# A change to a kernel

A Trainium2 kernel in raw Bass. Each change is traced through the code before it is run; then its result is given, and at the end why.

## The inputs

From the reference program:

~~~python
D_MODEL = 1024
BATCH = 1
SEQ = 256
DEPTH = 2
CTX_LEN = 256
GRID_W = 64
CHUNK = 64
CONV_W = 5
EPS = 1e-6
SSD_HEAD_DIM = 64
SSD_INNER = D_MODEL
SSD_HEADS = SSD_INNER // SSD_HEAD_DIM
SSD_GROUPS = 2
SSD_STATE = 128
SSD_CONV_DIM = SSD_INNER + 2 * SSD_GROUPS * SSD_STATE
GLA_HEADS = 4
GLA_KEY = D_MODEL // 2
GLA_VAL = D_MODEL
GLA_DK = GLA_KEY // GLA_HEADS
GLA_DV = GLA_VAL // GLA_HEADS
GLA_GATE_RANK = 16
GLA_GATE_NORM = 16.0
GDN_DK = 128
GDN_DV = 128
GDN_QK_HEADS = D_MODEL // GDN_DK
GDN_V_HEADS = 2 * GDN_QK_HEADS
GDN_KEY = GDN_QK_HEADS * GDN_DK
GDN_VAL = GDN_V_HEADS * GDN_DV
GDN_CONV_DIM = 2 * GDN_KEY + GDN_VAL
D_FF = ((8 * D_MODEL + 3 * 256 - 1) // (3 * 256)) * 256
EV_SPLITS = (SSD_INNER, SSD_CONV_DIM, SSD_HEADS, SSD_HEADS,
             GLA_KEY, GLA_KEY, GLA_VAL, GLA_VAL, GLA_GATE_RANK, GLA_GATE_RANK)
EV_IN = sum(EV_SPLITS)
EV_OUT = SSD_INNER + GLA_VAL
OD_IN = sum(OD_SPLITS)
OD_OUT = GDN_VAL
~~~

The reference program's inputs, by name, type and shape:

~~~text
x: float32 [1, 256, 1024]
c: float32 [1, 1024]
ctx: float32 [1, 256, 1024]
c_ctx: float32 [1024]
mod_w: float32 [2, 1024, 6144]
mod_b: float32 [2, 6144]
norm_mix: float32 [2, 1024]
norm_ffn: float32 [2, 1024]
ffn_w1: float32 [2, 1024, 2816]
ffn_w3: float32 [2, 1024, 2816]
ffn_w2: float32 [2, 2816, 1024]
ev_w_in: float32 [1, 1024, 5696]
ssd_conv_w: float32 [1, 5, 1536]
ssd_conv_b: float32 [1, 1536]
ssd_dt_bias: float32 [1, 2, 16]
ssd_a_log: float32 [1, 2, 16]
ssd_d: float32 [1, 16]
ssd_norm: float32 [1, 1024]
gla_gate_w: float32 [1, 2, 16, 512]
gla_gate_b: float32 [1, 2, 512]
gla_norm: float32 [1, 256]
ev_w_out: float32 [1, 2048, 1024]
od_w_in: float32 [1, 1024, 6208]
gdn_conv_w: float32 [1, 5, 4096]
gdn_dt_bias: float32 [1, 2, 16]
gdn_a_log: float32 [1, 2, 16]
gdn_norm: float32 [1, 128]
od_w_out: float32 [1, 2048, 1024]
final_norm: float32 [1024]
~~~

## The kernel

This version passes the check below. Parts that the changes do not touch are left out, as marked.

~~~python
from contextlib import ExitStack
import numpy as np
import concourse.bass as bass
from concourse import mybir
P = 128
F32 = mybir.dt.float32
ALU = mybir.AluOpType
ACT = mybir.ActivationFunctionType
AX_X = mybir.AxisListType.X
D = 1024
KC = D // P
CTX = 256
LAT = 256
T = CTX + LAT
TT = T // P
GRID_W = 64
ROWS = LAT // GRID_W
# ... lines 18 to 20 left out
D_FF = ((8 * D + 3 * 256 - 1) // (3 * 256)) * 256
FC = D_FF // P
# ... lines 23 to 35 left out
CB = 256
RING = 3
# ... lines 38 to 45 left out
    at = 0
# ... lines 47 to 57 left out
LOG_EXP, SILU = 6, 18
# ... lines 59 to 112 left out
MOD_FIRST = 4
LATE = 12 - MOD_FIRST
FIRST = 2 * MOD_FIRST
# ... lines 116 to 119 left out
           ("r0", 0): (12,), ("r0", 1): (13,), ("r0", 2): (14,), ("r0", 3): (15,)}
# ... lines 121 to 128 stand in the diff
        self.stages = {}
# ... lines 130 to 134 left out
        self.down = {}
    def block(self, stage, cols, kc, outs_end, group_of=None):
        if outs_end == "z":
            self.n_z += 2
            release = ("z", self.n_z)
        elif outs_end in ("up", "down"):
            release = (outs_end, group_of)
        elif outs_end is None:
            self.n_rows += 1
            release = ("rows", self.n_rows)
        elif outs_end:
            self.n_out += outs_end
            release = ("done", self.n_out)
        else:
            self.n_used += 1
            release = ("used", self.n_used)
        self.blocks.append((cols, kc, release))
        return len(self.blocks) - 1
    def stage(self, name, pieces):
        groups = []
        for parts, outs in pieces:
            first = self.n_out
            ids = [self.block(name, cols, kc, outs if i == len(parts) - 1 else 0)
                   for i, (cols, kc) in enumerate(parts)]
            groups.append((ids, first))
        self.stages[name] = groups
def make_plan():
    p = Plan()
# ... lines 163 to 173 stand in the diff
            p.stage(name, [([(CB, KC)], 2)])
            groups += p.stages[name]
            for half in LATE_AT.get((name, g), ()):
                p.late.append(p.block("late", 2 * CB, KC // 2, None if half % 2 else 0))
        p.stages[name] = groups
# ... lines 179 to 195 left out
def pack_weights(w):
# ... lines 197 to 199 left out
        part = mat[r0:r0 + kc * P, c0:c0 + cols].reshape(kc, P, cols).transpose(1, 0, 2)
# ... lines 201 to 219 left out
    def tail(i, w_out):
        wide(w_out, 0, D // CB, (KC, KC))
        for j in range(FC):
            tile_of = slice(j * P, (j + 1) * P)
# ... lines 224 to 230 stand in the diff
    ev, od = w["ev_w_in"][0], w["od_w_in"][0]
    mod(0, MOD_FIRST)
    with_late("xbc", ev, EV["xbc"], XBC_T // 2)
    put(np.concatenate([ev[:, EV["gl"]:EV["gl"] + 32], ev[:, EV["dt"]:EV["dt"] + 32]], 1), 0, KC, 0, 64)
    for half in LATE_AT["small0", 0]:
# ... lines 236 to 255 left out
    parts = {"c": c2, "norm_mix": col(w["norm_mix"]), "norm_ffn": col(w["norm_ffn"]),
             "final": col(w["final_norm"]), "mod_b": col(w["mod_b"]),
             "conv_w0": conv(w["ssd_conv_w"][0]), "conv_b0": col(w["ssd_conv_b"][0]),
             "conv_w1": conv(w["gdn_conv_w"][0]), "ssd_norm": col(w["ssd_norm"][0]),
             "gla_norm": col(w["gla_norm"][0]), "gdn_norm": col(w["gdn_norm"][0])}
# ... lines 261 to 270 left out
def backbone(nc, x_in, w_in, cols_in, rows_in, gate_in, const_in, out):
    plan = make_plan()
    ctx = ExitStack()
    with ctx:
        def sb(name, shape):
            name += "_sb"
            return ctx.enter_context(nc.sbuf_tensor(name, shape, F32))
        def sem(name):
            return ctx.enter_context(nc.semaphore(name))
        xT = sb("xT", [P, KC, T])
# ... lines 281 to 285 left out
        mod = sb("mod", [P, 2, 48, 2])
# ... lines 287 to 294 left out
        arena = sb("arena", [P, 20480])
        extra = sb("extra", [P, 3072])
        psum = ctx.enter_context(nc.psum_tensor("psum", [P, 8, 512], F32))
# ... lines 298 to 303 left out
        def area(where, start, *dims):
            n = int(np.prod(dims))
            a = where[:, start:start + n]
            assert start + n <= where.shape[1], (start, dims)
            names = "abcd"[:len(dims)]
            if len(dims) == 1:
                return a
            kw = {names[i]: dims[i] for i in range(len(dims) - 1)}
            return a.rearrange(f"p ({' '.join(names)}) -> p {' '.join(names)}", **kw)
# ... lines 313 to 329 left out
        hidden = area(arena, 0, FC, T)
        gate_act = ws[:, 0:T]
        mixT = area(arena, 0, 16, T)
        sides = area(arena, FC * T, 4, 4, CTX)
        first_copy, second_copy, fourth_copy, gate_near, gate_far, up_near, up_far = (ws[:, 512 + CTX * n:512 + CTX * (n + 1)] for n in range(7))
        weight_sums = area(ws, 2304, 2, 4, 4 * P)
        hidden_sums = [area(where, at, HALF_FC, CTX) for where, at in ((extra, 0), (arena, FC * T + 4 * KC // 2 * CTX), (ws, 6400))]
        UP_COPIES = (first_copy, second_copy, fourth_copy)
# ... lines 338 to 343 stand in the diff
        bT = area(arena, 16384, SSD_G, T)
        cT = area(arena, 17408, SSD_G, T)
# ... lines 346 to 381 left out
        mixT1 = area(arena, 0, 16, LAT)
# ... lines 383 to 477 left out
        SEVEN_HOMES = {"up0": (sides, UP_SUMS, UP_COPIES), "qkv": (QKV_SIDES, QKV_SUMS, QKV_COPIES), "up1": (sides, UP_SUMS, UP_COPIES)}
        SEVEN_BANKS = {"up0": ((4, 6), 5, 7), "qkv": ((0, 2), 1, 3), "up1": ((4, 6), 5, 7)}
        LATENTS_ONLY = {"up0": 0, "qkv": 0, "up1": 1}
        UNITS = [(stage, j) for stage in SEVENS for j in range(*SEVENS[stage])]
        def unit_no(stage, j):
            return UNITS.index((stage, j))
# ... lines 484 to 486 left out
        def unit_sums(stage, j):
            return SEVEN_HOMES[stage][1][unit_no(stage, j) % 2]
        def unit_bank(stage, j):
# ... lines 490 to 506 stand in the diff
        def half_width(a, i):
            return a[:, 0:(2 - i) * P].rearrange("p (s l) -> p s l", l=P)
# ... lines 509 to 530 left out
        s_w = [sem(f"weights_ready{i}") for i in range(RING)]
        s_first = [sem(f"first_weights_ready{i}") for i in range(FIRST)]
        s_used = sem("weights_used")
        s_done = sem("gemm_done")
        s_drained = [sem(f"bank_drained{i}") for i in range(4)]
# ... lines 536 to 539 left out
        S = {n: sem(n) for n in """
            ab_ln ab_raw beta c_ready decay dt_ln dt_raw edge edge_sums eps_set final_ready gk
            gk_ln gk_raw gl_ready gla_att gla_exp gla_far gla_kdec gla_lv gla_masked gla_near gla_out
            gla_qk gla_scores gla_taken gla_zeroed h_ready hidden k_tok k_tok1 k_tr k_tr1 l2_ln l2_mul l2_rs
            l2_sq l2_sum merged gated_last mix_rs mix_transposed mixed banks_zeroed mod_columns mod_copied mod_rows mod_taken mod1_used rows_copied rows_spread rs scaled
            square square_used ssd_bc ssd_diag ssd_dt ssd_exp ssd_masked ssd_p ssd_pair ssd_r ssd_seg ssd_summed ssd_x ssd_y
# ... lines 546 to 552 left out
        G = {n: sem(f"gdn_{n}") for n in """
            dec seg exp kk mul mask r_init r_out z z_copied off inv diag
            ks r v_added x vs_taken vn_taken sd s s_scaled q q_scaled q_taken o o_taken
            """.split()}
# ... lines 557 to 576 left out
        U = {n: sem(f"up_{n}") for n in "products copies adds sums sides".split()}
        W = {n: sem(f"down_{n}") for n in "products sums paired copied added".split()}
        PRODUCT, COPY, ADD = up_counts()
        block = ctx.enter_context(nc.Block())
        def drained(eng, b):
            eng.wait_ge(s_drained[b % 4], b // 4 + 1)
        def in_order(eng, steps):
            counts = {}
            def own(ins, s):
                counts[id(s)] = counts.get(id(s), 0) + 1
                eng.wait_ge(s, counts[id(s)])
            def link(ins):
                own(ins.then_inc(steps, 1), steps)
            return link, own
        def out_of(stage, g, f=0):
            return plan.stages[stage][g][1] + f
        CONVS = {"xbc": dict(tiles=XBC_T, n_tr=10, q_tiles=0, w="conv_w0"),
                 "qkv": dict(tiles=32, n_tr=32, q_tiles=8, w="conv_w1")}
# ... lines 595 to 604 left out
        def seg(s):
            return slice(s * CTX, s * CTX + LAT)
# ... lines 607 to 620 stand in the diff
            sp.dma_start(const[:, NCONST - 1:NCONST, :], consts[:, NCONST - 1:NCONST, :]).then_inc(s_in, 16)
            for n, (ncol, kc, release) in enumerate(plan.blocks):
                if n == plan.stages["ff0"][0][0][0]:
                    sp.wait_ge(S["gla_taken"], 16)
# ... lines 625 to 641 left out
                if n >= FIRST + RING:
                    kind, value = plan.blocks[n - RING][2]
                    if kind == "rows" and value > LATE:
# ... lines 645 to 651 stand in the diff
            sp.wait_ge(s_out, 16)
        @block.tensor
        def _(pe):
            def mm(o, l, r, start=True, stop=True, **kw):
                return nc.tensor.matmul(o, l, r, start=start, stop=stop, **kw)
# ... lines 657 to 702 left out
            def gemm(stage, g, src, total, lo=0, meanwhile=None):
                ids, first = plan.stages[stage][g]
                at = 0
                for i, n in enumerate(ids):
                    ncol, kc, _ = plan.blocks[n]
                    w = slot(n, ncol, kc)
                    block_ready(n)
                    for f in range(2):
                        b = first + f
                        if i == 0:
                            bank_free(b)
                        for c in range(kc):
                            last = mm(psum[:, b % 4, lo:T], w[:, c, f * P:(f + 1) * P], src(at + c),
                                      start=(at + c == 0), stop=(at + c == total - 1))
                        if i == len(ids) - 1:
                            last.then_inc(s_done, 1)
                        if f == 0:
                            between(stage, g)
                    if i < len(ids) - 1:
                        last.then_inc(s_used, 1)
                        if meanwhile:
                            meanwhile()
                    at += kc
# ... lines 726 to 823 left out
            def keep_clock(n):
                for _ in range(n):
                    mm(psum[:, 7, :], ones, cms("ident", 4).rearrange("p a b -> p (a b)"))
            def norm_total(tag):
                lo = NORMS[tag][2] * CTX
                pe.wait_ge(S["square_used"], NORM_AT[tag][0] * KC + KC - 3)
                mm(psum[:, 5, lo:T], ones, wide[:, 2, lo:T], start=True, stop=False).then_inc(S["square_used"], 1)
                for c in (KC - 2, KC - 1):
                    pe.wait_ge(S["square"], NORM_AT[tag][0] * KC + c + 1)
                    mm(psum[:, 5, lo:T], ones, wide[:, c % 2, lo:T], start=False, stop=(c == KC - 1)).then_inc(S["square_used"], 1)
            def norm_sum(tag, c):
# ... lines 835 to 846 stand in the diff
                first, end = SEVENS.get(stage, (info["tiles"] // 2,) * 2)
# ... lines 848 to 872 left out
                for t in (info["tiles"] - 2, info["tiles"] - 1):
# ... lines 874 to 1141 left out
            def key_rows(h):
# ... lines 1143 to 1145 left out
                    pe.wait_ge(S["k_tok1"], h - 1)
# ... lines 1147 to 1185 stand in the diff
            def sevens(stage, after=None):
                first, end = SEVENS[stage]
                i = LATENTS_ONLY[stage]
                spread, far_bank, near_bank = SEVEN_HOMES[stage][0], *SEVEN_BANKS[stage][1:]
                def product(bank, weights, tokens, start=True):
                    for c in range(4):
                        last = mm(half_width(psum[:, bank, :], i), weights(c), tokens(c), start=start and c == 0, stop=c == 3,
                                  skip_group_check=not start)
                    return last
                def raw_tokens(k, u):
                    return lambda c: token_halves(hT[:, 4 * k + c, i * CTX:T], i)[u]
                def side(n):
                    return lambda c: half_width(spread[:, n, c, :], i)
                def raw_weights(j, m, k):
                    a = unit_weights(stage, j)[1]
                    return lambda c: a[:, k, c, m, :]
                def summed(j, n):
                    a = unit_sums(stage, j)[:, n - 1, :]
                    return lambda c: a[:, c * P:(c + 1) * P]
                def common(j):
                    return unit_bank(stage, j)
                def p1(j):
# ... lines 1208 to 1210 left out
                    product(common(j), raw_weights(j, 0, 0), raw_tokens(0, 0)).then_inc(U["products"], 1)
                def p2(j):
                    if j > first:
                        pe.wait_ge(U["adds"], ADD["near", stage, j - 1])
# ... lines 1215 to 1221 stand in the diff
                def p7(j):
                    if j > first:
                        pe.wait_ge(U["adds"], ADD["up_near", stage, j - 1])
                    product(far_bank, summed(j, 3), side(2)).then_inc(U["products"], 1)
# ... lines 1226 to 1248 left out
            def ffn(i):
                lo = i * CTX
                gemm_after(f"ff{i}", lambda c: hT[:, c, lo:T], lo, f"ffn{i}")
# ... lines 1252 to 1258 stand in the diff
                    n, t = item_no(b, nl), nl % 4
# ... lines 1260 to 1265 left out
                        pe.wait_ge(conv_sems["qkv"]["tr_taken"], 16)
# ... lines 1267 to 1487 left out
            def gla_transposes():
# ... lines 1489 to 1495 stand in the diff
            gdn()
            def gdn_transposes():
                transpose_heads(range(5, 8))
# ... lines 1499 to 1505 stand in the diff
            link, own = in_order(act, steps["act"])
            def f(o, i, func, **kw):
                return nc.scalar.activation(o, i, func, **kw)
            def load_tables(n):
                nc.scalar.add_instruction(mybir.InstLoadActFuncSet(name=nc.get_next_instruction_name(), ins=[], outs=[], act_func_set_id=n))
# ... lines 1511 to 1520 left out
            def mod1_copy(q, bank):
# ... lines 1522 to 1524 left out
                own(f(mod_piece, psum[:, bank, :], ACT.Copy).then_inc(S["mod_copied"], 1), S["mod_copied"])
            def norm(tag):
# ... lines 1527 to 1534 stand in the diff
                for c in range(KC):
                    tile_no = c
                    if tag in DOWN_OF:
# ... lines 1538 to 1546 stand in the diff
                    else:
                        act.wait_ge(S["square_used"], n * KC + max(c - 2, 0))
                    home = wide[:, 2 if c == 0 and tag != "mix0" else c % 2, lo:T]
                    own(f(home, xT[:, tile_no, lo:T], ACT.Square).then_inc(S["square"], 1), S["square"])
# ... lines 1551 to 1566 left out
                n_tiles = CONVS[stage]["tiles"]
# ... lines 1568 to 1785 left out
            def second_copied(stage, j):
# ... lines 1787 to 1789 left out
                copied(stage, j, SEVEN_HOMES[stage][2][1])
# ... lines 1791 to 1803 stand in the diff
# ... lines 1804 to 2009 left out
        def _(dve):
            link, own = in_order(dve, steps["dve"])
            V = nc.vector
            def tt(o, a, b, op):
                return V.tensor_tensor(o, a, b, op)
            def stt(o, a, sc, b, op0, op1):
                return V.scalar_tensor_tensor(out=o, in0=a, scalar=sc, in1=b, op0=op0, op1=op1)
# ... lines 2017 to 2083 left out
                first, end = SEVENS.get(stage, (info["tiles"] // 2,) * 2)
# ... lines 2085 to 2139 left out
                evac(info["tiles"] - 2)
                evac(info["tiles"] - 1)
# ... lines 2142 to 2215 left out
            def gla():
# ... lines 2217 to 2291 left out
                for h in range(GLA_H):
                    for j in range(TT):
                        o = o0[:, j, h * GLA_DV:(h + 1) * GLA_DV]
                        ins = stt(o, o, stat[:, j * 4 + h:j * 4 + h + 1], r0[:, j, h * GLA_DV:(h + 1) * GLA_DV], ALU.mult, ALU.mult)
                        if j == TT - 1:
# ... lines 2297 to 2317 stand in the diff
                halves_ = hT[:, :, lo:T].rearrange("p (k c) (s u l) -> p k u c s l", k=2, u=2, l=P)
                b11, b12, b21, b22 = (halves_[:, k, u] for k in range(2) for u in range(2))
                t1, t2, t3, t4 = (sides[:, n, :, 0:(2 - i) * P].rearrange("p c (s l) -> p c s l", l=P) for n in range(4))
                link(tt(t1, b12, b11, ALU.subtract))
# ... lines 2322 to 2328 stand in the diff
                s1, s2, s3, s4 = (unit_sums(stage, j)[:, m, :].rearrange("p (c n) -> p c n", n=P) for m in range(4))
                dve.wait_ge(s_w[(block - FIRST) % RING], 16 * ((block - FIRST) // RING + 1))
# ... lines 2331 to 2337 left out
            def up(i):
                stage, width = f"up{i}", slice(0, (2 - i) * P)
                for j in range(PLAIN[i], FC):
                    near, far = token_halves(hidden[:, j, i * CTX:T], i)
# ... lines 2342 to 2348 stand in the diff
                    dve.wait_ge(U["products"], PRODUCT["p7", stage, j])
                    dve.wait_ge(U["copies"], COPY["u4", stage, j])
                    own(tt(up_far[:, width], fourth_copy[:, width], psum[:, 5, width], ALU.add).then_inc(U["adds"], 1), U["adds"])
                    dve.wait_ge(U["copies"], COPY["far", stage, j])
                    own(tt(far, half_width(gate_far, i), half_width(up_far, i), ALU.mult).then_inc(U["adds"], 1), U["adds"])
                    dve.wait_ge(U["products"], PRODUCT["p4", stage, j])
# ... lines 2355 to 2382 stand in the diff
                (c11, c12), (c21, c22) = (token_halves(a[:, 0:T - i * CTX], i) for a in down_out)
# ... lines 2384 to 2412 stand in the diff
                added_weights(i, PLAIN[i])
                for t in range(PLAIN[i]):
                    drained(dve, out_of(f"ff{i}", t, 0))
                    b = out_of(f"ff{i}", t, 1)
                    dve.wait_ge(s_done, b + 1)
                    tt(hidden[:, t, lo:T], gate_act[:, lo:T], psum[:, b % 4, lo:T], ALU.mult).then_inc(s_drained[b % 4], 1)
# ... lines 2419 to 2425 stand in the diff
                    PB, first = product_bank(n)
# ... lines 2427 to 2558 left out
            link(stt(dt, dt, 0.0, tmp128, ALU.max, ALU.add))
# ... lines 2560 to 2566 stand in the diff
            b = out_of("small1", 0)
            dve.wait_ge(s_done, b + 1)
# ... lines 2569 to 2586 left out
            dve.wait_ge(S["beta"], 1)
# ... lines 2588 to 2594 stand in the diff
        @block.gpsimd
        def _(pool):
            link, own = in_order(pool, steps["pool"])
            G_ = nc.gpsimd
            def tt(o, a, b):
                return G_.tensor_tensor(o, a, b, ALU.mult)
# ... lines 2601 to 2677 left out
            def token_sums(stage, tag):
                pool.wait_ge(S["h_ready"], NORM_AT[tag][1] + KC * 2)
                halves_ = hT[:, :, :].rearrange("p (k c) (s u l) -> p k u c s l", k=2, u=2, l=P)
                b11, b12, b21, b22 = (halves_[:, k, u] for k in range(2) for u in range(2))
                t1, t2, t3, t4 = (SEVEN_HOMES[stage][0][:, n].rearrange("p c (s l) -> p c s l", l=P) for n in range(4))
                link(G_.tensor_tensor(t1, b12, b11, ALU.subtract))
# ... lines 2684 to 2690 stand in the diff
                    block, a = unit_weights(stage, j)
                    s1, s2, s3, s4 = (unit_sums(stage, j)[:, m, :].rearrange("p (c n) -> p c n", n=P) for m in range(4))
                    pool.wait_ge(s_w[(block - FIRST) % RING], 16 * ((block - FIRST) // RING + 1))
                    if j > first + 1:
                        pool.wait_ge(U["products"], PRODUCT["p4", stage, j - 2])
                    link(G_.tensor_tensor(s1, a[:, 0, :, 1, :], a[:, 1, :, 1, :], ALU.add))
                    link(G_.tensor_tensor(s2, s1, a[:, 0, :, 0, :], ALU.subtract))
# ... lines 2698 to 2703 stand in the diff
            added_weights("qkv")
            pool.wait_ge(S["beta_lanes"], 1)
            pool.wait_ge(s_masks, 16)
# ... lines 2707 to 2712 stand in the diff
# ... lines 2713 to 2715 left out
    xT = np.concatenate([w["ctx"][0], w["x"][0]]).T.reshape(KC, P, T).transpose(1, 0, 2).reshape(P, -1)
# ... lines 2717 to 2726 left out
~~~

## The check

Each version is built for the chip and then run in the instruction-level simulator with its race detector on. The run must end, and the outputs must be finite and agree with the reference within bounds. A version can fail by a data race, a semaphore race, a deadlock, NaN or inf, wrong values, a read of memory that it has not written, or a refusal by the build. The simulator fills memory that was never written with NaN and refuses most reads of bytes that still belong to an earlier tile.

## Change 1, to the kernel above

~~~diff
--- before.py
+++ after.py
@@ -121,8 +121,10 @@
 PLAIN = (1, 1)
 SEVENS = {"up0": (PLAIN[0], FC), "qkv": (4, 16), "up1": (PLAIN[1], FC)}
 HALF_FC = FC // 2
-DOWN_PAIRS = (4, 4, HALF_FC - 8)
-DOWN_BLOCKS = len(DOWN_PAIRS) * (D // CB)
+DOWN_PAIRS = {"out0": (4, 4), "dn0": (4, 4, HALF_FC - 8), "out1": (4, 4), "dn1": (4, 4, HALF_FC - 8)}
+DOWN_AT = {name: sum(len(DOWN_PAIRS[n]) for n in list(DOWN_PAIRS)[:k]) * (D // CB) for k, name in enumerate(DOWN_PAIRS)}
+PAIRED_AT = {"out0": 0, "dn0": 4, "out1": 4 + HALF_FC, "dn1": 8 + HALF_FC}
+SIDES_AT = {"out0": 0, "up0": 4, "qkv": 5, "out1": 6, "up1": 10}
 class Plan:
     def __init__(self):
         self.blocks = []
@@ -163,11 +165,14 @@
     def sevens(name):
         for j in range(*SEVENS[name]):
             p.seven[name, j] = p.block(name, CB, KC, "up", (name, j))
+    def downs(name):
+        pairs = DOWN_PAIRS[name]
+        p.down[name] = [p.block(name, CB, 2 * pairs[k % len(pairs)], "down", (name, k)) for k in range(len(pairs) * (D // CB))]
     def layer_tail(i):
-        p.stage(f"out{i}", [([(CB, KC), (CB, KC)], 2)] * (D // CB))
+        downs(f"out{i}")
         p.stage(f"ff{i}", [([(CB, KC)], 2)] * PLAIN[i])
         sevens(f"up{i}")
-        p.down[i] = [p.block("down", CB, 2 * n, "down", (i, g, k)) for g in range(D // CB) for k, n in enumerate(DOWN_PAIRS)]
+        downs(f"dn{i}")
     def with_late(name, n):
         groups = []
         for g in range(n):
@@ -224,7 +229,7 @@
             put(np.concatenate([w["ffn_w1"][i][:, tile_of], w["ffn_w3"][i][:, tile_of]], 1), 0, KC, 0, CB)
         for g in range(D // CB):
             at = 0
-            for n in DOWN_PAIRS:
+            for n in DOWN_PAIRS[f"dn{i}"]:
                 two = [w["ffn_w2"][i][r * P:(r + n) * P, g * CB:(g + 1) * CB] for r in (at, HALF_FC + at)]
                 put(np.concatenate(two), 0, 2 * n, 0, CB)
                 at += n
@@ -338,6 +343,9 @@
         UP_SUMS = [weight_sums[:, n] for n in range(2)]
         p1_copy, u2_sum, u3_sum, u4_sum = (ws[:, 512 + CTX * n:512 + CTX * (n + 1)] for n in range(4))
         down_out = [ws[:, at:at + T] for at in (0, 1536)]
+        OUT_SUMS = [[area(arena, at, 4, 4 * P) for at in ats] for ats in ((16384, 8192), (4096, 6144))]
+        OUT_SIDES = [[[area(arena, at, 4, CTX) for at in ats] for ats in two]
+                     for two in (((18432, 19456, 10240), (12288, 13312, 14336)), ((8192, 9216, 10240), (11264, 12288, 13312)))]
         z0 = area(arena, 0, TT, D)
         x0 = area(arena, 8192, TT, D)
         y0 = area(arena, 12288, TT, D)
@@ -490,17 +498,36 @@
             return SEVEN_BANKS[stage][0][unit_no(stage, j) % 2]
         def raw_halves(tile):
             return [raw[:, tile, :, PAD + P * u:PAD + P * (u + 1)] for u in range(2)]
-        def down_block(i, k):
-            n = plan.down[i][k]
-            pairs = DOWN_PAIRS[k % 3]
+        def down_part(stage, k):
+            return divmod(k, len(DOWN_PAIRS[stage]))
+        def down_block(stage, k):
+            n, part = plan.down[stage][k], down_part(stage, k)[1]
+            pairs = DOWN_PAIRS[stage][part]
             a = ring[:, (n - FIRST) % RING, 0:2 * pairs * CB].rearrange("p (k c m n) -> p k c m n", k=2, c=pairs, m=2)
-            return n, pairs, sum(DOWN_PAIRS[:k % 3]), a
-        def down_sums(i, k):
-            return weight_sums[:, (unit_no(f"up{i}", FC - 1) + 1 + k) % 2]
-        def down_products(i, k, bank=4):
-            return 4 * (DOWN_BLOCKS * i + k) + bank
-        def down_banks(k):
-            return ((0, 1, 2, (3, 0)), (4, 6, 7, (3, CTX)))[k // 3 % 2]
+            return n, pairs, sum(DOWN_PAIRS[stage][:part]), a
+        def down_sums(stage, k):
+            if stage.startswith("out"):
+                return OUT_SUMS[int(stage[3:])][k % 2]
+            return weight_sums[:, (unit_no(f"up{stage[2:]}", FC - 1) + 1 + k) % 2]
+        def down_products(stage, k, bank=4):
+            return 4 * (DOWN_AT[stage] + k) + bank
+        def down_banks(g):
+            return ((0, 1, 2, (3, 0)), (4, 6, 7, (3, CTX)))[g % 2]
+        def down_tokens(stage, q):
+            if stage.startswith("dn"):
+                return hidden[:, q, int(stage[2:]) * CTX:T], hidden[:, HALF_FC + q, int(stage[2:]) * CTX:T]
+            mixed_ = mixT if stage == "out0" else mixT1
+            c = q // 4 * KC + q % 4
+            return mixed_[:, c, :], mixed_[:, c + 4, :]
+        def down_side(stage, n, q):
+            if stage.startswith("dn"):
+                return half_width(hidden_sums[n][:, q, :], int(stage[2:]))
+            i = int(stage[3:])
+            return half_width(OUT_SIDES[i][q // 4][n][:, q % 4, :], i)
+        def group_no(stage):
+            return list(DOWN_PAIRS).index(stage) * (D // CB)
+        def done_at(stage, g, tiles=0):
+            return 2 * (group_no(stage) + g) + tiles
         def token_halves(a, i):
             a = a.rearrange("p (s u l) -> p s u l", u=2, l=P)
             return [a[:, :, u, :] for u in range(2)]
@@ -607,14 +634,13 @@
         def span(stage, t):
             return slice(segs(stage, t)[0] * CTX, T)
         NORM_AT = {"mix0": (0, 0), "ffn0": (1, 16), "mix1": (2, 32), "ffn1": (3, 48), "fin": (4, 56)}
-        NORM_OF = {"ffn0": "out0", "ffn1": "out1"}
-        DOWN_OF = {"mix1": 0, "fin": 1}
+        DOWN_OF = {"ffn0": "out0", "mix1": "dn0", "ffn1": "out1", "fin": "dn1"}
         MIX_AT = {"ssd": (0, 0, 1), "gla": (8, 8, 2), "gdn": (16, 12, 1)}
         NORMS = {"mix0": (0, 0, 0), "ffn0": (0, 1, 0), "mix1": (1, 0, 0), "ffn1": (1, 1, 1), "fin": (None, None, 1)}
         @block.sync
         def _(sp):
             consts = const_in.rearrange("p (a b) -> p a b", b=P)
-            out1 = plan.stages["out1"][0][0][0]
+            out1 = plan.down["out1"][0]
             sp.dma_start(cols[:, :], cols_in).then_inc(s_in, 16)
             sp.dma_start(rows[:, :], rows_in).then_inc(s_in, 16)
             sp.dma_start(const[:, 0:6, :], consts[:, 0:6, :]).then_inc(s_in, 16)
@@ -645,7 +671,7 @@
                         sp.wait_ge(S["mod_rows"], value - LATE)
                     else:
                         sp.wait_ge({"done": s_done, "used": s_used, "rows": S["late_rows"], "z": S["z_done"], "up": U["products"], "down": W["products"]}[kind],
-                               PRODUCT[("p4", *value)] if kind == "up" else down_products(value[0], 3 * value[1] + value[2]) if kind == "down" else value)
+                               PRODUCT[("p4", *value)] if kind == "up" else down_products(*value) if kind == "down" else value)
                 sp.dma_start(ring[:, (n - FIRST) % RING, 0:kc * ncol], w_in[n, :, 0:kc * ncol]).then_inc(s_w[(n - FIRST) % RING], 16)
             sp.wait_ge(S["final_ready"], KC)
             sp.dma_start(out.rearrange("p (a b) -> p a b", b=LAT), xT[:, :, CTX:T]).then_inc(s_out, 16)
@@ -835,12 +861,6 @@
                 lo = NORMS[tag][2] * CTX
                 pe.wait_ge(S["square"], NORM_AT[tag][0] * KC + c + 1)
                 mm(psum[:, 5, lo:T], ones, wide[:, c % 2, lo:T], start=(c == 0), stop=(c == KC - 1)).then_inc(S["square_used"], 1)
-            def gemm_and_norm(stage, src, total, tag, meanwhile=None):
-                for g in range(D // CB):
-                    gemm(stage, g, src, total, lo=NORMS[tag][2] * CTX, meanwhile=meanwhile if g == 0 else None)
-                norm_total(tag)
-                if tag != "fin":
-                    keep_clock(4)
             def conv_stage(stage):
                 C = conv_sems[stage]
                 info = CONVS[stage]
@@ -1147,39 +1167,64 @@
                 for j in range(TT):
                     last = nc.tensor.transpose(psum[:, 6 + h % 2, j * P:(j + 1) * P], k1[:, h, j * P:(j + 1) * P], ident)
                 last.then_inc(S["k_tr1"], 1)
-            def down(i, tag):
-                def tokens(c, u):
-                    return token_halves(hidden[:, c, i * CTX:T], i)[u]
-                def side(n, c):
-                    return half_width(hidden_sums[n][:, c, :], i)
-                for k in range(DOWN_BLOCKS):
-                    block, pairs, at, a = down_block(i, k)
-                    sums = down_sums(i, k)
-                    banks = down_banks(k)
-                    g, part = k // 3, k % 3
+            def downs(stage, tag, meanwhile=None):
+                i = int(stage[-1])
+                parts = len(DOWN_PAIRS[stage])
+                def tokens(q, member, u):
+                    return token_halves(down_tokens(stage, q)[member], i)[u]
+                for k in range(parts * (D // CB)):
+                    block, pairs, at, a = down_block(stage, k)
+                    sums = down_sums(stage, k)
+                    g, part = down_part(stage, k)
+                    b0, b1, b2, (b3, b3_at) = down_banks(g)
                     block_ready(block)
-                    if g == 0:
-                        pe.wait_ge(W["paired"], HALF_FC * i + at + pairs)
+                    if g == 0 and stage.startswith("dn"):
+                        pe.wait_ge(W["paired"], PAIRED_AT[stage] + at + pairs)
                     if part == 0 and g > 1:
-                        pe.wait_ge(W["added"], KC * i + 2 * (g - 1))
+                        pe.wait_ge(W["added"], done_at(stage, g - 1))
                     def product(bank, half, opens, weights, moving):
                         o = psum[:, bank, half * CTX:half * CTX + (2 - i) * P].rearrange("p (s l) -> p s l", l=P)
                         for c in range(pairs):
-                            last = mm(o, weights(c), moving(at + c), start=opens and part == 0 and c == 0, stop=part == 2 and c == pairs - 1,
+                            last = mm(o, weights(c), moving(at + c), start=opens and part == 0 and c == 0, stop=part == parts - 1 and c == pairs - 1,
                                       skip_group_check=True)
                         return last
+                    def raw_weights(k, m):
+                        return lambda c: a[:, k, c, m, :]
                     def summed(n):
                         return lambda c: sums[:, n - 1, c * P:(c + 1) * P]
-                    product(banks[0], 0, True, lambda c: a[:, 0, c, 0, :], lambda c: tokens(c, 0))
-                    pe.wait_ge(W["sums"], DOWN_BLOCKS * i + k + 1)
-                    product(banks[0], 1, False, summed(2), lambda c: side(1, c)).then_inc(W["products"], 1)
-                    product(banks[1], 0, True, summed(3), lambda c: tokens(c, 1))
-                    product(banks[1], 1, False, summed(1), lambda c: side(0, c)).then_inc(W["products"], 1)
-                    product(banks[2], 0, True, summed(4), lambda c: tokens(HALF_FC + c, 1))
-                    product(banks[2], 1, False, lambda c: a[:, 1, c, 1, :], lambda c: side(2, c)).then_inc(W["products"], 1)
-                    if part == 0 and g > 0:
-                        pe.wait_ge(W["added"], KC * i + 2 * g)
-                    product(banks[3][0], banks[3][1] // CTX, True, lambda c: a[:, 1, c, 0, :], lambda c: tokens(HALF_FC + c, 0)).then_inc(W["products"], 1)
+                    def side(n):
+                        return lambda q: down_side(stage, n, q)
+                    if g == 0 and stage.startswith("out"):
+                        def side_ready(n):
+                            if part == 0:
+                                pe.wait_ge(U["sides"], SIDES_AT[stage] + n)
+                            else:
+                                pe.wait_ge(W["paired"], PAIRED_AT[stage] + 4)
+                        product(b0, 0, True, raw_weights(0, 0), lambda q: tokens(q, 0, 0))
+                        product(b3, b3_at // CTX, True, raw_weights(1, 0), lambda q: tokens(q, 1, 0))
+                        pe.wait_ge(W["sums"], DOWN_AT[stage] + k + 1)
+                        product(b2, 0, True, summed(4), lambda q: tokens(q, 1, 1))
+                        side_ready(1)
+                        product(b1, 1, True, summed(1), side(0))
+                        side_ready(2)
+                        product(b0, 1, False, summed(2), side(1)).then_inc(W["products"], 1)
+                        side_ready(3)
+                        product(b1, 0, False, summed(3), lambda q: tokens(q, 0, 1)).then_inc(W["products"], 1)
+                        side_ready(4)
+                        product(b2, 1, False, raw_weights(1, 1), side(2)).then_inc(W["products"], 2)
+                    else:
+                        product(b0, 0, True, raw_weights(0, 0), lambda q: tokens(q, 0, 0))
+                        pe.wait_ge(W["sums"], DOWN_AT[stage] + k + 1)
+                        product(b0, 1, False, summed(2), side(1)).then_inc(W["products"], 1)
+                        product(b1, 0, True, summed(3), lambda q: tokens(q, 0, 1))
+                        product(b1, 1, False, summed(1), side(0)).then_inc(W["products"], 1)
+                        product(b2, 0, True, summed(4), lambda q: tokens(q, 1, 1))
+                        product(b2, 1, False, raw_weights(1, 1), side(2)).then_inc(W["products"], 1)
+                        if part == 0 and g > 0:
+                            pe.wait_ge(W["added"], done_at(stage, g))
+                        product(b3, b3_at // CTX, True, raw_weights(1, 0), lambda q: tokens(q, 1, 0)).then_inc(W["products"], 1)
+                    if k == 0 and meanwhile:
+                        meanwhile()
                 norm_total(tag)
                 if tag != "fin":
                     keep_clock(4)
@@ -1215,7 +1260,7 @@
                     product(near_bank, raw_weights(j, 0, 1), raw_tokens(1, 0)).then_inc(U["products"], 1)
                 def p6(j):
                     if j == first:
-                        pe.wait_ge(U["sides"], list(SEVENS).index(stage) + 1)
+                        pe.wait_ge(U["sides"], SIDES_AT[stage] + 1)
                     pe.wait_ge(U["sums"], unit_no(stage, j) + 1)
                     pe.wait_ge(U["copies"], COPY["p1", stage, j])
                     product(common(j), summed(j, 2), side(1), start=False).then_inc(U["products"], 1)
@@ -1252,7 +1297,7 @@
                 for j in range(1, PLAIN[i]):
                     gemm(f"ff{i}", j, lambda c: hT[:, c, lo:T], KC, lo=lo)
                 sevens(f"up{i}")
-                down(i, ("mix1", "fin")[i])
+                downs(f"dn{i}", ("mix1", "fin")[i])
             def gdn():
                 def item(b, nl):
                     s, ty, e0 = batch(b)
@@ -1489,7 +1534,7 @@
                 transpose_mix("gla", o0, 8, TT)
                 pe.wait_ge(S["mixed"], 16)
             pe.wait_ge(S["gla_taken"], 16)
-            gemm_and_norm("out0", lambda c: mixT[:, c, :], 16, "ffn0", gla_transposes)
+            downs("out0", "ffn0", gla_transposes)
             ffn(0)
             small1_and_first_queries()
             conv_stage("qkv")
@@ -1499,7 +1544,7 @@
                 pe.wait_ge(S["mixed"], 24)
             transpose_heads(range(5))
             pe.wait_ge(S["mixed"], 20)
-            gemm_and_norm("out1", lambda c: mixT1[:, c, :], 16, "ffn1", gdn_transposes)
+            downs("out1", "ffn1", gdn_transposes)
             ffn(1)
         @block.scalar
         def _(act):
@@ -1527,8 +1572,9 @@
                 i, which, s_lo = NORMS[tag]
                 lo = s_lo * CTX
                 n, h_before = NORM_AT[tag]
+                if tag in ("mix1", "fin"):
+                    load_tables(LOG_EXP)
                 if tag in DOWN_OF:
-                    load_tables(LOG_EXP)
                     down_copies(DOWN_OF[tag], 0)
                 if tag == "mix0":
                     act.wait_ge(s_x, 16)
@@ -1538,9 +1584,7 @@
                         tile_no = c ^ 1
                         if c > 0 and c % 2 == 0:
                             down_copies(DOWN_OF[tag], c // 2)
-                        act.wait_ge(W["added"], KC * DOWN_OF[tag] + c + 1)
-                    elif n > 0:
-                        drained(act, out_of(NORM_OF[tag], c // 2, c % 2))
+                        act.wait_ge(W["added"], done_at(DOWN_OF[tag], 0, c + 1))
                     if tag == "mix0":
                         if c > 1:
                             act.wait_ge(S["square_used"], c - 1)
@@ -1791,13 +1835,13 @@
             def fourth_copied(stage, j):
                 act.wait_ge(U["products"], PRODUCT["p5", stage, j])
                 copied(stage, j, SEVEN_HOMES[stage][2][2])
-            def down_copies(i, g):
-                width = slice(0, (2 - i) * P)
-                k = 3 * g + 2
-                act.wait_ge(W["products"], down_products(i, k, 1))
+            def down_copies(stage, g):
+                width = slice(0, (2 - int(stage[-1])) * P)
+                k = (g + 1) * len(DOWN_PAIRS[stage]) - 1
+                act.wait_ge(W["products"], down_products(stage, k, 1))
                 if g > 0:
-                    act.wait_ge(W["added"], KC * i + 2 * g)
-                own(f(p1_copy[:, width], psum[:, down_banks(k)[0], width], ACT.Copy).then_inc(W["copied"], 1), W["copied"])
+                    act.wait_ge(W["added"], done_at(stage, g))
+                own(f(p1_copy[:, width], psum[:, down_banks(g)[0], width], ACT.Copy).then_inc(W["copied"], 1), W["copied"])
             def gdn_inputs():
                 act.wait_ge(S["ab_raw"], 1)
                 log1p_exp_neg_abs(te, das, S["ab_ln"])
@@ -2297,21 +2341,21 @@
                             own(ins.then_inc(S["merged"], 1), S["merged"])
                         else:
                             link(ins)
-            def residual(stage, i, which):
-                for t in range(KC):
-                    b = out_of(stage, t // 2, t % 2)
-                    dve.wait_ge(s_done, b + 1)
-                    for s in range(i, 2):
-                        x, y = xT[:, t, seg(s)], psum[:, b % 4, seg(s)]
-                        if stage == "out1":
-                            x = x.rearrange("p (r w) -> p r w", w=GRID_W)
-                            y = y.rearrange("p (w r) -> p r w", r=ROWS)
-                        ins = stt(x, y, mod[:, i, 16 + 24 * which + t, s:s + 1], x, ALU.mult, ALU.add)
-                        if s == 1:
-                            ins.then_inc(s_drained[b % 4], 1)
-                            dve.wait_ge(s_drained[b % 4], b // 4 + 1)
-                        else:
-                            link(ins)
+            def out_begun(i):
+                stage = f"out{i}"
+                if i == 1:
+                    dve.wait_ge(S["mixed"], 20)
+                    halves_ = mixT1[:, 0:KC, :].rearrange("p (m c) (u l) -> p m u c l", m=2, l=P)
+                    b11, b12, b21, b22 = (halves_[:, m, u] for m in range(2) for u in range(2))
+                    t1, t2, t4 = (OUT_SIDES[1][0][n][:, :, 0:P] for n in range(3))
+                    for n, (o, x, y) in enumerate(((t1, b12, b11), (t2, b22, t1), (b12, b22, b12), (t4, b21, t2))):
+                        tt(o, x, y, ALU.subtract).then_inc(U["sides"], 1)
+                        dve.wait_ge(U["sides"], SIDES_AT[stage] + n + 1)
+                down_added_weights(stage, 1)
+                for q in range(4, 8):
+                    dve.wait_ge(S["mixed"], (8 + q + 5, 16 + (8 + q % 4 + 4) // 2 + 1)[i])
+                    pair_sums(stage, q)
+                downs(stage, 2)
             def token_sums(i):
                 lo = i * CTX
                 dve.wait_ge(S["h_ready"], NORM_AT[f"ffn{i}"][1] + KC * (2 - i))
@@ -2322,7 +2366,7 @@
                 link(tt(t2, b22, t1, ALU.subtract))
                 tt(t3, b22, b12, ALU.subtract)
                 tt(t4, b21, t2, ALU.subtract).then_inc(U["sides"], 1)
-                dve.wait_ge(U["sides"], list(SEVENS).index(f"up{i}") + 1)
+                dve.wait_ge(U["sides"], SIDES_AT[f"up{i}"] + 1)
             def added_weights(i, j):
                 stage = f"up{i}"
                 block, a = unit_weights(stage, j)
@@ -2342,7 +2386,7 @@
                     if j + 1 < FC:
                         added_weights(i, j + 1)
                     else:
-                        down_added_weights(i, 0)
+                        down_added_weights(f"dn{i}", 0)
                     dve.wait_ge(U["products"], PRODUCT["p2", stage, j])
                     dve.wait_ge(U["copies"], COPY["p1", stage, j])
                     own(tt(gate_near[:, width], first_copy[:, width], psum[:, 7, width], ALU.add).then_inc(U["adds"], 1), U["adds"])
@@ -2355,28 +2399,30 @@
                     own(tt(up_near[:, width], second_copy[:, width], psum[:, 5, width], ALU.add).then_inc(U["adds"], 1), U["adds"])
                     own(tt(near, half_width(gate_near, i), half_width(up_near, i), ALU.mult).then_inc(S["hidden"], 1), S["hidden"])
                     if j >= HALF_FC:
-                        pair_sums(i, j - HALF_FC)
-            def pair_sums(i, c):
-                b11, b12 = token_halves(hidden[:, c, i * CTX:T], i)
-                b21, b22 = token_halves(hidden[:, HALF_FC + c, i * CTX:T], i)
-                t1, t2, t4 = (half_width(a[:, c, :], i) for a in hidden_sums)
+                        pair_sums(f"dn{i}", j - HALF_FC)
+            def pair_sums(stage, q):
+                i = int(stage[-1])
+                (b11, b12), (b21, b22) = (token_halves(a, i) for a in down_tokens(stage, q))
+                t1, t2, t4 = (down_side(stage, n, q) for n in range(3))
                 link(tt(t1, b12, b11, ALU.subtract))
                 link(tt(t2, b22, t1, ALU.subtract))
                 tt(b12, b22, b12, ALU.subtract)
                 own(tt(t4, b21, t2, ALU.subtract).then_inc(W["paired"], 1), W["paired"])
-            def down_added_weights(i, k):
-                block, pairs, at, a = down_block(i, k)
-                s1, s2, s3, s4 = (down_sums(i, k)[:, m, 0:pairs * P].rearrange("p (c n) -> p c n", n=P) for m in range(4))
+            def down_added_weights(stage, k):
+                block, pairs, at, a = down_block(stage, k)
+                s1, s2, s3, s4 = (down_sums(stage, k)[:, m, 0:pairs * P].rearrange("p (c n) -> p c n", n=P) for m in range(4))
                 dve.wait_ge(s_w[(block - FIRST) % RING], 16 * ((block - FIRST) // RING + 1))
                 if k > 1:
-                    dve.wait_ge(W["products"], down_products(i, k - 2))
+                    dve.wait_ge(W["products"], down_products(stage, k - 2))
                 link(tt(s1, a[:, 0, :, 1, :], a[:, 1, :, 1, :], ALU.add))
                 link(tt(s2, s1, a[:, 0, :, 0, :], ALU.subtract))
                 tt(s3, a[:, 0, :, 0, :], a[:, 0, :, 1, :], ALU.subtract)
-                own(tt(s4, a[:, 1, :, 0, :], s2, ALU.subtract).then_inc(W["sums"], 1), W["sums"])
-            def down_taken(i, g):
-                k = 3 * g + 2
-                b0, b1, b2, (b3, half) = down_banks(k)
+                tt(s4, a[:, 1, :, 0, :], s2, ALU.subtract).then_inc(W["sums"], 1)
+                dve.wait_ge(W["sums"], DOWN_AT[stage] + k + 1)
+            def down_taken(stage, g):
+                i = int(stage[-1])
+                k = (g + 1) * len(DOWN_PAIRS[stage]) - 1
+                b0, b1, b2, (b3, half) = down_banks(g)
                 width = slice(0, (2 - i) * P)
                 second = slice(CTX, CTX + (2 - i) * P)
                 own_half = slice(half, half + (2 - i) * P)
@@ -2384,29 +2430,34 @@
                 def half_of(bank, part):
                     return psum[:, bank, part].rearrange("p (s l) -> p s l", l=P)
                 def added(t, out):
+                    at = 16 if stage.startswith("out") else 40
                     for s in range(i, 2):
-                        x = xT[:, t, seg(s)]
-                        ins = stt(x, out[:, (s - i) * CTX:(s - i + 1) * CTX], mod[:, i, 40 + t, s:s + 1], x, ALU.mult, ALU.add)
+                        x, y = xT[:, t, seg(s)], out[:, (s - i) * CTX:(s - i + 1) * CTX]
+                        if stage == "out1":
+                            x = x.rearrange("p (r w) -> p r w", w=GRID_W)
+                            y = y.rearrange("p (w r) -> p r w", r=ROWS)
+                        ins = stt(x, y, mod[:, i, at + t, s:s + 1], x, ALU.mult, ALU.add)
                     own(ins.then_inc(W["added"], 1), W["added"])
-                dve.wait_ge(W["copied"], 4 * i + g + 1)
+                dve.wait_ge(W["copied"], group_no(stage) + g + 1)
                 link(tt(u2_sum[:, width], p1_copy[:, width], psum[:, b0, second], ALU.add))
-                dve.wait_ge(W["products"], down_products(i, k, 2))
+                dve.wait_ge(W["products"], down_products(stage, k, 2))
                 link(tt(u3_sum[:, width], u2_sum[:, width], psum[:, b1, width], ALU.add))
                 tt(u4_sum[:, width], u2_sum[:, width], psum[:, b1, second], ALU.add)
                 link(tt(c22, half_width(u3_sum, i), half_of(b1, second), ALU.add))
-                dve.wait_ge(W["products"], down_products(i, k, 3))
+                dve.wait_ge(W["products"], down_products(stage, k, 3))
                 tt(c12, half_width(u4_sum, i), half_of(b2, width), ALU.add)
                 link(tt(c21, half_width(u3_sum, i), half_of(b2, second), ALU.add))
                 added(2 * g + 1, down_out[1])
-                dve.wait_ge(W["products"], down_products(i, k, 4))
+                dve.wait_ge(W["products"], down_products(stage, k, 4))
                 link(tt(c11, half_width(p1_copy, i), half_of(b3, own_half), ALU.add))
                 added(2 * g, down_out[0])
-            def down(i):
-                for k in range(DOWN_BLOCKS):
-                    if k + 1 < DOWN_BLOCKS:
-                        down_added_weights(i, k + 1)
-                    if k % 3 == 2:
-                        down_taken(i, k // 3)
+            def downs(stage, begun=1):
+                parts = len(DOWN_PAIRS[stage])
+                for k in range(parts * (D // CB)):
+                    if k + 1 >= begun and k + 1 < parts * (D // CB):
+                        down_added_weights(stage, k + 1)
+                    if k % parts == parts - 1:
+                        down_taken(stage, k // parts)
             def ffn(i):
                 lo = i * CTX
                 token_sums(i)
@@ -2419,7 +2470,7 @@
                     dve.wait_ge(s_drained[b % 4], b // 4 + 1)
                     own(ts(stat[:, 31:32], stat[:, 31:32], 0.0, None, ALU.mult).then_inc(S["hidden"], 1), S["hidden"])
                 up(i)
-                down(i)
+                downs(f"dn{i}")
             def gdn():
                 def item(b, nl):
                     n, t = item_no(b, nl), nl % 4
@@ -2560,7 +2611,7 @@
             own(stt(da, dt, -1.0, bc(a_exp[:, 0:32], 1, TT), ALU.mult, ALU.mult).then_inc(S["decay"], 1), S["decay"])
             ssd()
             gla()
-            residual("out0", 0, 0)
+            out_begun(0)
             norm("ffn0")
             ffn(0)
             norm("mix1")
@@ -2588,7 +2639,7 @@
             own(V.transpose(b_lane.rearrange("p a b -> p (a b)"), beta.rearrange("p a b -> p (a b)")).then_inc(S["beta_lanes"], 1), S["beta_lanes"])
             conv_stage("qkv")
             gdn()
-            residual("out1", 1, 0)
+            out_begun(1)
             norm("ffn1")
             ffn(1)
             norm("fin")
@@ -2684,7 +2735,25 @@
                 link(G_.tensor_tensor(t2, b22, t1, ALU.subtract))
                 G_.tensor_tensor(t3, b22, b12, ALU.subtract)
                 G_.tensor_tensor(t4, b21, t2, ALU.subtract).then_inc(U["sides"], 1)
-                pool.wait_ge(U["sides"], list(SEVENS).index(stage) + 1)
+                pool.wait_ge(U["sides"], SIDES_AT[stage] + 1)
+            def first_out_weights(stage):
+                block, pairs, at, a = down_block(stage, 0)
+                s1, s2, s3, s4 = (down_sums(stage, 0)[:, m, 0:pairs * P].rearrange("p (c n) -> p c n", n=P) for m in range(4))
+                pool.wait_ge(s_w[(block - FIRST) % RING], 16 * ((block - FIRST) // RING + 1))
+                link(G_.tensor_tensor(s1, a[:, 0, :, 1, :], a[:, 1, :, 1, :], ALU.add))
+                link(G_.tensor_tensor(s2, s1, a[:, 0, :, 0, :], ALU.subtract))
+                G_.tensor_tensor(s3, a[:, 0, :, 0, :], a[:, 0, :, 1, :], ALU.subtract)
+                G_.tensor_tensor(s4, a[:, 1, :, 0, :], s2, ALU.subtract).then_inc(W["sums"], 1)
+                pool.wait_ge(W["sums"], DOWN_AT[stage] + 1)
+            def ssd_sums():
+                halves_ = mixT[:, 0:KC, :].rearrange("p (m c) (s u l) -> p m u c s l", m=2, u=2, l=P)
+                b11, b12, b21, b22 = (halves_[:, m, u] for m in range(2) for u in range(2))
+                t1, t2, t4 = (OUT_SIDES[0][0][n].rearrange("p c (s l) -> p c s l", l=P) for n in range(3))
+                for n, (o, x, y) in enumerate(((t1, b12, b11), (t2, b22, t1), (b12, b22, b12), (t4, b21, t2))):
+                    if n == 3:
+                        pool.wait_ge(S["gla_taken"], 16)
+                    G_.tensor_tensor(o, x, y, ALU.subtract).then_inc(U["sides"], 1)
+                    pool.wait_ge(U["sides"], SIDES_AT["out0"] + n + 1)
             def added_weights(stage):
                 first, end = SEVENS[stage]
                 for j in range(first, end):
@@ -2698,6 +2767,11 @@
                     G_.tensor_tensor(s3, a[:, 0, :, 0, :], a[:, 0, :, 1, :], ALU.subtract)
                     G_.tensor_tensor(s4, a[:, 1, :, 0, :], s2, ALU.subtract).then_inc(U["sums"], 1)
                     pool.wait_ge(U["sums"], unit_no(stage, j) + 1)
+            pool.wait_ge(S["mixed"], 8)
+            pool.wait_ge(S["gla_lv"], 48)
+            pool.wait_ge(S["gla_exp"], 80)
+            first_out_weights("out0")
+            ssd_sums()
             norm_squares("ffn0")
             norm_squares("mix1")
             token_sums("qkv", "mix1")
@@ -2707,6 +2781,8 @@
             pool.wait_ge(S["edge"], 2)
             pool.wait_ge(conv_sems["qkv"]["tr_taken"], 16)
             gdn()
+            pool.wait_ge(G["sd"], 28)
+            first_out_weights("out1")
             norm_squares("ffn1")
             norm_squares("fin")
 def kernel(**inputs):
~~~

### Trace

1. The hunks, in the diff's order.
- Plan constants: `DOWN_PAIRS` becomes a dict over out0, dn0, out1 and dn1, with counter bases `DOWN_AT`, `PAIRED_AT` and `SIDES_AT`.
- Plan: the out stages become eight "down" blocks each, and no longer add to `n_out`. The packing loop uses `DOWN_PAIRS[f"dn{i}"]`.
- New arena views: `OUT_SUMS` and `OUT_SIDES`.
- Helpers: `down_block`, `down_sums`, `down_tokens`, `down_side`, `group_no`, `done_at`.
- Sync: `out1` index and the release lookup by stage name.
- PE: `gemm_and_norm` goes. `downs` takes its place, with a separate order for group 0 of an out stage (banks 0 to 3, semaphores `U["sides"]`, `W["paired"]`, `W["sums"]`, `W["products"]`).
- ACT: norm and `down_copies` work by stage.
- DVE: `residual` goes; `out_begun`, `pair_sums`, `down_added_weights`, `down_taken` and `downs` work by stage.
- Pool: `first_out_weights`, `ssd_sums`, and new waits before `norm_squares("ffn0")` and `norm_squares("ffn1")`.

2. Packing against the plan. Is the out weight still laid out as the new reader expects? `wide(w_out, 0, D // CB, (KC, KC))` packs two blocks of 8 row tiles per column group. The plan gives `2 * pairs` = 8 chunks per block and 2 blocks for each of 4 groups. Part 0 holds row tiles 0..7 (k=0: 0..3, k=1: 4..7) and part 1 holds 8..15. `down_tokens` gives c = q // 4 * 8 + q % 4, so q=0 is tiles 0 and 4, q=3 is 3 and 7, q=4 is 8 and 12, q=7 is 11 and 15. These agree.

3. Counter bases. `DOWN_AT` is 0, 8, 20, 28, from 2·4, 3·4, 2·4. `PAIRED_AT` is 0, 4, 4+HALF_FC, 8+HALF_FC, which fits four out pairs and HALF_FC dn pairs. `SIDES_AT` is 0, 4, 5, 6, 10, which fits 4, 1, 1, 4, 1 increments. `done_at` advances 8 per stage. These numbers match their writers.

4. `W["products"]` in group 0 of an out stage. The increments are 1 (bank 0), 1 (bank 1) and 2 (bank 2), so 4 per k as `down_products` assumes. Bank 3 is written before all of them, and matmuls complete in program order by the Trainium skill's tensor engine page, so the fourth count covers bank 3. The DVE wait at 3 is met at 4, which is late but sound. Whether a matmul may carry an increment of 2 is less plain: the overview lists compute semaphores as incrementing by 1. No printed builder line refuses it, so this stays a small risk.

5. `first_mm` in that reordered group. Does a second start in a bank erase a half already begun? Each of banks 0, 3, 2 and 1 is opened once with `opens=True`, and the other halves pass False. For bank 1 the opener is now half 1, and half 0 comes later with False: its bits are clear, so it overwrites first and then adds. Part 1 never starts, because `start=opens and part == 0 and c == 0`. The PSUM page's rule of one start per bank is kept.

6. Sums made by two engines. For out0, k=0 is made by Pool (`first_out_weights`) and k=1 by DVE (`down_added_weights(stage, 1)`), both incrementing `W["sums"]`. PE waits for 1 to read Pool's buffer. Can DVE's increment meet that wait? In `out_begun(0)` DVE waits only for the DMA of its block; the `k > 1` wait does not apply. No printed line places Pool's increment before DVE's. Lines 2217 to 2291 of `gla` are left out, so an order through them cannot be excluded. The suspicion remains open.

7. DVE, `out_begun(0)`, first trip of the loop:
`for q in range(4, 8): dve.wait_ge(S["mixed"], (8 + q + 5, 16 + (8 + q % 4 + 4) // 2 + 1)[i])`.
For i=0 the first element is 8+q+5: q=4 gives 17, q=5 gives 18, q=6 gives 19, q=7 gives 20. What does `mixed` reach here? The pair q reads tiles q+4 and q+8, that is up to 12 for q=4 and up to 15 for q=7. With one count per tile those need 13 and 16.

8. Is the count really one per tile at this point? `MIX_AT` starts ssd at 0, gla at 8 and gdn at 16. Pool waits `S["mixed"]` 8 before the SSD tiles 0..7, and PE's `gla_transposes` ends with `pe.wait_ge(S["mixed"], 16)`. So out0's sixteen tiles give 16. For gdn, DVE waits 20 before tiles 0..7 of `mixT1` and PE waits 24 at the end, so gdn adds 8 counts of two tiles each above a base of 16. The i=1 element agrees: q=4 gives 16 + 12 // 2 + 1 = 23, and q=7 gives 16 + 15 // 2 + 1 = 24. The i=0 element uses q where the other uses `q % 4`, and is four too high.

9. Could the seventeenth count arrive while DVE waits? It belongs to gdn's transposes. PE issues those after `downs("out0", ...)`, `ffn(0)` and `conv_stage("qkv")`. In `downs("out0")` at k=1, part 1, PE calls `side_ready(1)`, which is `pe.wait_ge(W["paired"], PAIRED_AT["out0"] + 4)` = 4. `W["paired"]` is incremented only by `pair_sums`, which DVE reaches after the wait at 17. PE waits for DVE, DVE waits for a count that only later PE work can lead to. The cycle closes on every schedule.

10. Does PE reach k=1 first? At k=0 it needs `W["sums"]` 1 and sides 1 to 4. DVE has already issued its weights for k=1, and Pool's last `ssd_sums` step waits for `gla_taken` 16, which PE itself passes before `downs`. Then `meanwhile()` runs the GLA transposes and `mixed` comes to 16. PE goes on to k=1 and stops at `W["paired"]`; ACT stops in `down_copies` for the products of k=1; Pool stops in `norm_squares("ffn0")` or shortly after, behind norm inputs that never come.

11. Remaining places, briefly. With the residual gone, `s_drained` loses 8 drains and `n_out` 8 counts per layer, both multiples of 4, so the bank rotation stays aligned. The arena reuse at 8192 for DVE's k=1 sums depends on GLA lines left out. In `added`, "out1" keeps the row and column rearrangement that `residual` had. In `ssd_sums` each of the four increments is followed by its own wait, so t1 is landed before t2 reads it.

12. Weighing. The `W["sums"]` order in step 6 is possible but rests on unseen lines, and the increment of 2 is unproved as a fault. The wait on `mixed` at 17 is certain: only 16 counts can exist before out0 finishes, and out0 cannot finish without `pair_sums`. The forecast is a hang in the first layer's out projection, with DVE held at `S["mixed"]` and PE at `W["paired"]`.

Verdict before the run: it deadlocks (chance of passing: 4 in 100).

### Result

The version failed with a semaphore race.

~~~text
SemaphoreRace: DVE (I-13577) increments semaphore 251:down_sums from 1 to 2 and is not ordered after Pool (I-17506)'s wait for it >= 1, which can be met by Pool (I-17504) (incremented it to 1) and also by this update: on hardware the wait may pass after either.
~~~

## Trying a fix

Step 6 left this open: DVE's `sums` update 1 to 2 is ordered after neither Pool's increment (I-17504) nor its wait (I-17506). DVE must wait for Pool's count; `out_begun` covers out0 and out1. Steps 7 to 9 found `mixed` 17 unreachable; 16 covers all GLA tiles.

~~~diff
--- before.py
+++ after.py
@@ -2352,7 +2352,8 @@
                         tt(o, x, y, ALU.subtract).then_inc(U["sides"], 1)
                         dve.wait_ge(U["sides"], SIDES_AT[stage] + n + 1)
+                dve.wait_ge(W["sums"], DOWN_AT[stage] + 1)
                 down_added_weights(stage, 1)
                 for q in range(4, 8):
-                    dve.wait_ge(S["mixed"], (8 + q + 5, 16 + (8 + q % 4 + 4) // 2 + 1)[i])
+                    dve.wait_ge(S["mixed"], (16, 16 + (8 + q % 4 + 4) // 2 + 1)[i])
                     pair_sums(stage, q)
                 downs(stage, 2)
~~~

DVE's count 2, and 22 for out1, now follows Pool's counted increment, so both Pool's and PE's waits are safe. Pool's first sums need nothing from `out_begun`, so the wait closes no printed cycle. PE's GLA transposes bring `mixed` to 16 before PE needs `paired`. The arena views at 8192 and 12288, and banks 0 to 3 without a drain wait, rest on left-out lines and could hide another race. Chance of passing: 66 in 100.

The patched version passed the check.

The pass shows that the two waits together suffice in the simulator, which is no run on a chip. No run tested either alone. The wait for `sums` cures the race that the message names in out0 and gives out1 the same order, but stands before `s1`, so the overlap with Pool's first sums is lost. The constant 16 removes the wait for 17 with more order than the tiles need: q=4 reads tiles 8 and 12, for which 13 suffices.

## Why change 1 failed

The rule comes from the message: a wait for at least a count must not be open to an increment that is ordered neither after the wait nor after the increments it counted. Before the change only DVE raised `W["sums"]`, each time with its own wait behind it, and `residual` did the out stages without that counter.

A chip could be harmed: PE's wait at k=0 is also for 1, and DVE's early increment could meet it. PE could then read Pool's unfinished `s4`, since `summed(4)` is used before the first `side_ready`. The Trainium skill's architecture page says that engines synchronise only through semaphores. Harm depends on timing and was not run.

The second fault has its own rule: a wait for a count that only work behind the waiting engine can raise never ends, whatever the timing.

The trace in hindsight. Step 6 found the pair and then left it: "The suspicion remains open", because `gla` is partly left out. It also looked at PE's wait, where the message names Pool's own. To order DVE safely, `gla` would have to wait for Pool's increment itself or for a signal that is ordered after it. The next printed signal is the new `U["sides"]` in `ssd_sums`; the one after it, in `norm_squares("ffn0")`, likely needs tiles that DVE adds only later, in `downs(stage, 2)`. The diff does not touch the left-out lines of `gla`, so the step could very likely have closed as a fault.

Step 12 then ranked by certainty and not by place. `down_added_weights(stage, 1)` stands before the loop with the wait at 17, so the race is met first.

The hang of steps 7 to 10 holds by arithmetic, but no run reached it: the first stopped at the race, and the patched version no longer waits for 17. The increment of 2 in step 4 stands unchanged in the patched version, so the check accepts it.

To carry over. When a change lets a second engine raise a counter that one engine used to raise alone, check for each wait that every increment it does not count is ordered after that wait, or after the increments that it counts; waiting for the earlier engine's value is one way. Rank faults by their place in the instruction stream.
